# A change to a kernel

A Trainium2 kernel in Tile. Each change is traced through the code before it is run; then its result is given, and at the end why.

## The inputs

From the reference program:

~~~python
D_MODEL = 1024
BATCH = 1
SEQ = 256
DEPTH = 2
ROPE_THETA = 10000.0
NORM_EPS = 1e-6
Q_BLOCK = 128
NEG_INF = -1e30
FORCE_SCORE = 1e6
DA_HEADS = 4
DA_HEAD_DIM = 64
DA_V_DIM = 2 * DA_HEAD_DIM
SSM_HEADS = 8
SSM_HEAD_DIM = 64
SSM_D_INNER = SSM_HEADS * SSM_HEAD_DIM
SSM_GROUPS = 2
SSM_STATE = 128
SSM_CONV = 4
SSM_CHUNK = 256
SSM_CONV_CH = SSM_D_INNER + 2 * SSM_GROUPS * SSM_STATE
NSA_HEADS = 8
NSA_KV_GROUPS = 2
NSA_HEAD_DIM = 64
NSA_CMP_BLOCK = 32
NSA_CMP_STRIDE = 16
NSA_SEL_BLOCK = 64
NSA_TOP_N = 16
NSA_WINDOW = 512
NSA_KV = NSA_KV_GROUPS * NSA_HEAD_DIM
MLA_HEADS = 4
MLA_Q_RANK = 256
MLA_KV_RANK = 128
MLA_NOPE_DIM = 128
MLA_ROPE_DIM = 64
MLA_V_DIM = 128
D_FF = 2816
N_EXPERTS = 8
TOP_K = 2
EVEN_SPLITS = (DA_HEADS * 2 * DA_HEAD_DIM, DA_HEADS * 2 * DA_HEAD_DIM, DA_HEADS * DA_V_DIM,
               SSM_D_INNER, SSM_CONV_CH, SSM_HEADS)
EVEN_IN = sum(EVEN_SPLITS)
EVEN_MIX = DA_HEADS * DA_V_DIM + SSM_D_INNER
ODD_IN = sum(ODD_SPLITS)
~~~

The reference program's inputs, by name, type and shape:

~~~text
x: float32 [1, 256, 1024]
ev_norm_mix: float32 [1, 1024]
ev_w_in: float32 [1, 1024, 3080]
da_q_gain: float32 [1, 64]
da_k_gain: float32 [1, 64]
da_lambda: float32 [1, 4, 64]
da_subln_gain: float32 [1, 128]
ssm_conv_w: float32 [1, 4, 1024]
ssm_conv_b: float32 [1, 1024]
ssm_dt_bias: float32 [1, 8]
ssm_a_log: float32 [1, 8]
ssm_d: float32 [1, 8]
ssm_norm_gain: float32 [1, 512]
ev_w_out: float32 [1, 1024, 1024]
ev_norm_ffn: float32 [1, 1024]
ffn_w_gate: float32 [1, 1024, 2816]
ffn_w_up: float32 [1, 1024, 2816]
ffn_w_down: float32 [1, 2816, 1024]
od_norm_mix: float32 [1, 1024]
od_w_in: float32 [1, 1024, 1752]
nsa_q_gain: float32 [1, 64]
nsa_k_gain: float32 [1, 3, 64]
nsa_cmp_pos: float32 [1, 2, 32, 64]
nsa_cmp_w1: float32 [1, 2, 2048, 64]
nsa_cmp_w2: float32 [1, 2, 64, 64]
mla_cq_gain: float32 [1, 256]
mla_ckv_gain: float32 [1, 128]
mla_w_uq: float32 [1, 256, 768]
mla_w_ukv: float32 [1, 128, 1024]
mla_qn_gain: float32 [1, 128]
mla_qr_gain: float32 [1, 64]
mla_kn_gain: float32 [1, 128]
mla_kr_gain: float32 [1, 64]
od_w_out: float32 [1, 1024, 1024]
od_norm_ffn: float32 [1, 1024]
moe_router: float32 [1, 1024, 8]
moe_w_gate: float32 [1, 8, 1024, 2816]
moe_w_up: float32 [1, 8, 1024, 2816]
moe_w_down: float32 [1, 8, 2816, 1024]
~~~

## The kernel

This version passes the check below. Parts that the changes do not touch are left out, as marked.

~~~python
import math
from contextlib import ExitStack
import numpy as np
import concourse.bass as bass
import concourse.tile as tile
from concourse import mybir
from concourse._compat import with_exitstack
F32 = mybir.dt.float32
F32R = mybir.dt.float32r
I32 = mybir.dt.int32
U32 = mybir.dt.uint32
AF = mybir.ActivationFunctionType
OP = mybir.AluOpType
AX = mybir.AxisListType
PSUM = bass.MemoryType.PSUM
P = 128
EPS = 1e-6
NEG = -1e30
FC = 11
LAM0 = 0.8 - 0.6 * math.exp(-0.3 * 0)
CP = [("ident", 128), ("u3", 384), ("negm", 128), ("cc", 128), ("ss", 128)]
C0 = [("strict", 128), ("wdt", 64), ("gq", 64), ("gqs", 64), ("gk", 64), ("gks", 64),
      ("convw", 32), ("convb", 8), ("dtb", 8), ("alog", 8), ("dsk", 8), ("lam", 256),
      ("gsub", 128), ("gssd", 512), ("gffn0", 8)]
C1 = [("gmix1", 8), ("cc15", 64), ("ss15", 64), ("g32", 2), ("rep", 128), ("mskr", 4),
# ... lines 26 to 32 stand in the diff
        d[n] = (o, w)
        o += w
    return d, o
SPECS = {"cp": CP, "c0": C0, "c1": C1, "c2": C2}
OFF = {k: _offsets(v) for k, v in SPECS.items()}
LA = 3
RAW = 4
# ... lines 40 to 47 stand in the diff
class _Op:
    __slots__ = ("i", "alts", "preds", "succs", "allocs", "touch", "late", "start")
class Recorder:
    ENG = ("PE", "Activation", "DVE", "Pool", "SP")
    SAME, HOP, HOP_PE = 0.13, 0.14, 0.22
# ... lines 53 to 56 left out
    def __init__(self):
        self.on, self.late = False, 0
        self.rings, self.ring_of, self.held = {}, {}, {}
        self.reset()
    def reset(self):
        self.ops, self.wr, self.rd, self.first = [], {}, {}, {}
        self.fence, self.since = None, []
        self.when = {}
    def tile(self, pool, shape, dt, key, bufs, **kw):
        t = pool.tile(shape, dt, bufs=bufs, **kw)
        self.rings[key] = bufs
        self.ring_of[t.tensor.name] = key
        return t
    @staticmethod
    def region(ap):
        if ap.space == bass.MemoryType.DRAM:
            return None
        dims = ap.ap
        p0, f0 = divmod(ap.offset, dims[0][0])
        f1 = f0 + 1 + sum(s * (n - 1) for s, n in dims[1:])
        return ap.tensor.name, p0, p0 + dims[0][1], f0, f1, ap.space == PSUM
    def add(self, alts, outs, ins, table=None):
# ... lines 79 to 81 left out
        rr = [r for r in map(self.region, ins) if r is not None]
        ww = [r for r in map(self.region, outs) if r is not None]
        o.touch = {r[0] for r in rr + ww}
        o.start = max((t for r in rr for lo, hi, t in self.when.get(r[0], ()) if lo < r[4] and r[3] < hi), default=0.0)
        for n in o.touch:
            if n in self.ring_of and n not in self.wr and n not in self.held:
                o.allocs.append(n)
                self.first[n] = o.i
            elif n in self.first:
                o.preds.add(self.first[n])
            self.wr.setdefault(n, [])
            self.rd.setdefault(n, [])
        pe = alts[0][0] == "PE"
# ... lines 95 to 103 left out
        for r in rr:
            self.rd[r[0]].append((o.i, r, pe))
        for r in ww:
            self.wr[r[0]].append((o.i, r, pe))
        if table == "load":
            o.preds.update(self.since)
            self.since = []
            if self.fence is not None:
                o.preds.add(self.fence)
            self.fence = o.i
        elif table == "use":
            if self.fence is not None:
                o.preds.add(self.fence)
            self.since.append(o.i)
        self.ops.append(o)
    def hold(self, tiles):
        self.held.update({ap.tensor.name: True for ap in tiles if ap.tensor.name in self.ring_of})
    def flush(self, keep=(), busy={}):
        ops = self.ops
        for o in ops:
            for j in o.preds:
                ops[j].succs.append(o.i)
        keepn = {ap.tensor.name for ap in keep}
        self.held = {n: True for n in self.held if any(n in o.touch for o in ops)}
        tail = [0.0] * len(ops)
        for o in reversed(ops):
            tail[o.i] = min(a[1] for a in o.alts) + max((tail[j] + self.HOP for j in o.succs), default=0.0)
        best = None
        for alpha, *way, late, after in self.WAYS:
            give = (0.0, late, after, 4.0)
            span, log = self.run([tail[o.i] - alpha * o.i - give[o.late] for o in ops], keepn, busy, way)
            if best is None or span < best[0]:
                best = span, log
        for n in [n for n in self.held if n not in keepn]:
            del self.held[n]
        self.hold(keep)
        for _, _, alt in best[1]:
            alt[2]()
        self.span = best[0]
        self.reset()
    def hop(self, e, f):
        if e == f:
            return 0.0 if e in ("PE", "SP") else self.SAME
        return self.HOP_PE if "PE" in (e, f) else self.HOP
# ... lines 148 to 150 left out
    def run(self, prio, keepn, held_up, way):
# ... lines 152 to 154 left out
        for o in ops:
            for n in o.touch:
                left[n] = left.get(n, 0) + 1
            for n in o.allocs:
                order.setdefault(self.ring_of[n], []).append(n)
# ... lines 160 to 162 left out
        used = dict(live)
# ... lines 164 to 173 left out
        rank = {n: i for k in order for i, n in enumerate(order[k])}
        alive = {k: set() for k in {*order, *(self.ring_of[n] for n in self.held)}}
        def room(n):
# ... lines 177 to 253 left out
class Proxy:
    def __init__(self, rec, name, eng, cost):
        self.rec, self.name, self.eng, self.cost = rec, name, eng, cost
# ... lines 257 to 305 left out
def kernel_body(ctx: ExitStack, tc: tile.TileContext, a, out: bass.AP):
    nc = tc.nc
    rec = Recorder()
    T = Proxy(rec, "PE", nc.tensor, pe_cost)
    V = Proxy(rec, "DVE", nc.vector, dve_cost)
    S = Proxy(rec, "Activation", nc.scalar, act_cost)
# ... lines 312 to 316 left out
    smp = ctx.enter_context(tc.tile_pool(name="sm", bufs=1))
    wkp = ctx.enter_context(tc.tile_pool(name="wk", bufs=1))
    psp = ctx.enter_context(tc.tile_pool(name="ps", bufs=1, space=PSUM))
    class scope:
        def __init__(self, name):
            self.st = ExitStack()
            self.name, self.pool = name, self.st.enter_context(tc.tile_pool(name="act" + name, bufs=1))
# ... lines 324 to 327 left out
    def tw(n=512, np_=P, dt=F32):
        return rec.tile(wkp, [P, 512], dt, "tw", TW, name="tw")[:np_, :n]
    def pa():
        return rec.tile(psp, [P, 512], F32, "ps", 8, name="ps")
    def small(shape, name, bufs=None, dt=F32):
        bufs = bufs or (6 if name in ("rs_o1", "nm", "sums") else 4 if name[:2] in ("rs", "ss") else 2)
        return rec.tile(smp, shape, dt, "sm" + name, bufs, name=name)
    def gtile(shape, dt, name, bufs=1):
        return rec.tile(glob, shape, dt, "gl" + name, bufs, name=name)
    def resid():
        return gtile([P, 2048], F32, "xres", 2).rearrange("p (b d) -> p b d", b=2)
# ... lines 339 to 351 left out
        def f(n, lo=0, hi=None):
            o, w = OFF[pk][0][n]
            return packs[pk][:, o + lo:o + (w if hi is None else hi)]
        return f
    kp, k0, k1, k2 = kf("cp"), kf("c0"), kf("c1"), kf("c2")
    def fence(name):
        S.preload_act_table_set(name, table="load")
    def tact(out_, in_, func, **kw):
        return S.activation(out_, in_, func, table="use", **kw)
# ... lines 361 to 370 left out
    def flex(out_, in_, scale=None):
# ... lines 372 to 379 left out
    def load(src, t=None, pieces=1, n=2048):
        r = raw_tile() if t is None else t
        step = -(-n // pieces)
        for c in [0, 1024, 512, 1536] if pieces == 4 else range(0, n, step):
            dma(r[:, c:min(n, c + step)], src[:, c:min(n, c + step)])
        return r[:, :n]
# ... lines 386 to 393 left out
    def unit(src, n=2048):
        return split(load(src, n=n), n)
# ... lines 396 to 404 left out
    def mmx(o, l, r, start, stop):
        T.matmul(o, l, r, start=start, stop=stop, skip_group_check=True)
    def bc(ap, shape):
        return ap.to_broadcast(shape)
    def rstd(ss, n, dim, np_=P, out_=None):
        r = small([P, n], f"rs_r{n}")[:np_]
        tact(r, ss, AF.Ln, scale=1.0 / dim, bias=eps[:np_])
        tact(r, r, AF.Exp, scale=-0.5)
# ... lines 413 to 417 left out
        o = small([P, n], f"rs_o{n}")[:np_] if out_ is None else out_
        V.scalar_tensor_tensor(o, t, 1.5, r, op0=OP.add, op1=OP.mult)
        return o
    def norm_heads(src, nh, d, np_=P):
        ss = small([P, nh], f"ss{nh}")[:np_]
        sqv = tw(nh * d, np_).rearrange("p (h d) -> p h d", d=d)
        if nh == 1:
            S.activation(sqv, src, AF.Square, accum_out=ss)
        else:
            S.activation(sqv, src, AF.Square)
            V.reduce_sum(ss, sqv, axis=AX.X)
        r = rstd(ss, nh, d, np_)
        xnv = tw(nh * d, np_).rearrange("p (h d) -> p h d", d=d)
        either([xnv], [src, r],
               (V, [("tensor_tensor", (xnv, src, bc(r[:, :, None], [np_, nh, d]), OP.mult), {})]),
               (S, [("activation", (xnv[:, h], src[:, h], AF.Copy), {"scale": r[:, h:h + 1]}) for h in range(nh)]))
        return xnv
    def rope(xn, nh, tab, dst, np_=P):
        bv = tw(nh * 64, np_).rearrange("p (h d) -> p h d", d=64)
        V.tensor_tensor(bv[:, :, 0:32], xn[:, :, 32:64], bc(tab[:, 1, None, 0:32], [np_, nh, 32]), OP.mult)
        V.tensor_tensor(bv[:, :, 32:64], xn[:, :, 0:32], bc(tab[:, 1, None, 32:64], [np_, nh, 32]), OP.mult)
        V.tensor_tensor(dst, xn, bc(tab[:, 0, None, :], [np_, nh, 64]), OP.mult)
        V.tensor_tensor(dst, dst, bv, OP.add)
    def rope_table(g, gs, name, scale=None):
        t = at([P, 2, 2, 64], name) if isinstance(name, str) else name
        cc = kp("cc").rearrange("p (b d) -> p b d", b=2)
        ss = kp("ss").rearrange("p (b d) -> p b d", b=2)
        G.tensor_tensor(t[:, :, 0, :], cc, bc(g[:, None, :], [P, 2, 64]), OP.mult)
        G.tensor_tensor(t[:, :, 1, :], ss, bc(gs[:, None, :], [P, 2, 64]), OP.mult)
        if scale is not None:
            G.tensor_scalar(t, t, scale, None, op0=OP.mult)
        return t
    def block_rstd(x, b, out_=None):
        scr = tw().bitcast(mybir.dt.bfloat16)
        ss = small([P, 1], "ssx")
        S.activation(scr, x[:, b, :], AF.Square, accum_out=ss)
        return rstd(ss, 1, 1024, out_=out_)
    def feat_tiles():
        return (gtile([P, 8, 256], F32R, "fh"), gtile([P, 8, 256], F32R, "fl"))
    def split_gain(h, l, s, gain):
        flex(h, s, gain)
        V.scalar_tensor_tensor(l, s, gain, h.bitcast(F32), op0=OP.mult, op1=OP.subtract)
    def transposes(srcs, dst_ps):
        for i, s in enumerate(srcs):
            T.transpose(dst_ps[:, i * P:(i + 1) * P], s, ident)
    def feat_of(x, gain):
        h = feat_tiles()
        rs = [block_rstd(x, b) for b in range(2)]
        for kq in range(4):
            tp = pa()
            transposes([x[:, b, (2 * kq + i) * P:(2 * kq + i + 1) * P] for i in range(2) for b in range(2)], tp)
            for i in range(2):
                k = 2 * kq + i
                split_gain(h[0][:, k, :], h[1][:, k, :], tp[:, i * 256:(i + 1) * 256], gain[:, k:k + 1])
        return h, rs
    def proj_tok(h, units, n, evac):
        ps = [pa() for b in range(2)]
        for u, (wh, wl) in enumerate(units):
            for b in range(2):
                for kk in range(4):
                    k = 4 * u + kk
                    mm3(ps[b][:, :n], h[0][:, k, b * P:(b + 1) * P], h[1][:, k, b * P:(b + 1) * P],
                        wh[:, kk * n:(kk + 1) * n], wl[:, kk * n:(kk + 1) * n], k == 0, k == 7)
# ... lines 481 to 483 left out
        def f(b, ps):
            raw = tw().rearrange("p (h d) -> p h d", d=64)
            flex(raw.rearrange("p h d -> p (h d)"), ps, rx[b])
            xn = norm_heads(raw, 8, 64)
            rot = tw().rearrange("p (h d) -> p h d", d=64)
            rope(xn, 8, tab[:, b], rot)
            tp = pa()
            transposes([rot[:, 2 * i:2 * i + 2, :].rearrange("p h d -> p (h d)") for i in range(4)], tp)
            flex(dstT[:, :, b * P:(b + 1) * P], tp.rearrange("p (i t) -> p i t", i=4))
        return f
    def mask_add(ps):
        mmx(ps, identr, negmr, False, True)
    def softmax_exp(s2, pr, sums):
        n = s2.shape[1]
        nm = small([P, 2], "nm")
        V.tensor_reduce(nm[:, :n], s2, axis=AX.X, op=OP.max, negate=True)
        for c in range(n):
            tact(pr[:, c, :], s2[:, c, :], AF.Exp, bias=nm[:, c:c + 1], accum_out=sums[:, c:c + 1])
# ... lines 502 to 505 left out
        tp = pa()
# ... lines 507 to 510 left out
    class MixProj:
        def __init__(self, x, w, wrow):
            self.x, self.w, self.wrow = x, w, wrow
            self.mT = feat_tiles()
            self.o = resid()
        def feat(self, u, b, lo, src):
            mT, n = self.mT, src.shape[1] // P
            tp = pa()
            transposes([src[:, i * P:(i + 1) * P] for i in range(n)], tp)
            tv = tp[:, :n * P].rearrange("p (i t) -> p i t", i=n)
            ks = slice(4 * u + lo, 4 * u + lo + n)
            hh = mT[0][:, ks, b * P:(b + 1) * P]
            flex(hh, tv)
            V.tensor_tensor(mT[1][:, ks, b * P:(b + 1) * P], tv, hh.bitcast(F32), OP.subtract)
        def weights(self, u):
            return [unit(self.w[self.wrow + 2 * u + c]) for c in range(2)]
        def half(self, u, ws, b):
            mT = self.mT
            src = self.x if u else self.o
            for c, (wh, wl) in enumerate(ws):
                cs = slice(c * 512, (c + 1) * 512)
                ps = pa()
                for kk in range(4):
                    k = 4 * u + kk
                    mm3(ps, mT[0][:, k, b * P:(b + 1) * P], mT[1][:, k, b * P:(b + 1) * P],
# ... lines 536 to 543 stand in the diff
                if n == 2:
                    self.free += more[1]
                self.make()
            rec.late = 0
        def load(self):
            while self.free and len(self.raws) < len(self.srcs):
                j = len(self.raws)
# ... lines 551 to 569 stand in the diff
            return u
    def ff_order(w, bases):
        ch = [w_ for b in bases for w_ in range(b, b + 3 * FC, 3)]
        o = []
        for i, c in enumerate(ch):
            o += [w[c], w[c + 1]]
            if i:
                o.append(w[ch[i - 1] + 2])
        return o + [w[ch[-1] + 2]]
    def ff_gu(st, xs, gu, u, ahead=True):
        wh, wl = st.next(ahead)
        for b in range(len(xs)):
            for kk in range(4):
                k = 4 * u + kk
                mm3(gu[b], xs[b][0][:, k, :], xs[b][1][:, k, :], wh[:, kk * 512:(kk + 1) * 512],
                    wl[:, kk * 512:(kk + 1) * 512], k == 0, k == 7)
    def ff_act(gu, scales, act=None):
        hs = []
        for b in range(len(gu)):
            si = tw(256)
            (act or tact)(si, gu[b][:, 0:256], AF.Silu, scale=scales[b])
            hh = tw(256)
            V.scalar_tensor_tensor(hh, gu[b][:, 256:512], scales[b], si, op0=OP.mult, op1=OP.mult)
            hs.append(hh)
        return hs
    def ff_tr(hs):
        n = 2 * len(hs) * P
        tp = pa()
        transposes([h[:, i * P:(i + 1) * P] for i in range(2) for h in hs], tp)
        th, tl = tw(n, dt=F32R), tw(n, dt=F32R)
        S.activation(th, tp[:, :n], AF.Copy)
        V.tensor_tensor(tl, tp[:, :n], th.bitcast(F32), OP.subtract)
        return th, tl
    def ff_dn(st, t, yps, first, last):
        wh, wl = st.next()
        nb = len(yps)
        order = [(b, i, hf) for b in range(nb) for i in range(2) for hf in range(2)]
        for b, i, hf in sorted(order, key=lambda o: o[2]) if last else order:
            rec.late = HALF if last and hf else 0
            sl = slice((i * nb + b) * P, (i * nb + b + 1) * P)
            ws = slice(i * 1024 + hf * 512, i * 1024 + (hf + 1) * 512)
            mm3(yps[b][hf], t[0][:, sl], t[1][:, sl], wh[:, ws], wl[:, ws], first and i == 0, last and i == 1)
    man = ExitStack()
    man.enter_context(tc.manual_schedule())
    rec.on = True
# ... lines 615 to 623 left out
    raw0 = [load(a["w0"][u], pieces=2) for u in range(2)]
# ... lines 625 to 631 left out
    for k in range(8):
        split_gain(hT[0][:, k, :], hT[1][:, k, :], xrv[:, k, :], gmix[:, k:k + 1])
    rx = [block_rstd(x0, b) for b in range(2)]
    rrow_ps = pa()
    for b in range(2):
        mmx(rrow_ps[:, b * P:(b + 1) * P], bc(rx[b], [P, P]), ident, True, True)
# ... lines 638 to 640 left out
    S.activation(dth, k0("wdt"), AF.Copy)
# ... lines 642 to 647 left out
    ea = small([P, 8], "ea", 1)
    tact(ea, k0("alog"), AF.Exp)
# ... lines 650 to 652 left out
    le = small([P, 2], "le")
    V.reduce_sum(le, lt, axis=AX.X)
    tact(le, le, AF.Exp)
    nlam = small([P, 1], "nlam", 1)
    V.tensor_tensor(nlam, le[:, 1:2], le[:, 0:1], OP.subtract)
    V.tensor_scalar(nlam, nlam, -LAM0, None, op0=OP.add)
    for g in range(2):
        ps = [pa() for i in range(2)]
        for u in range(2):
            wh, wl = split(raw0[u]) if g == 0 else unit(a["w0"][2 + u])
            for c in range(4):
                o = ps[c // 2][:, (c % 2) * 256:(c % 2) * 256 + 256]
                for kk in range(4):
                    k = 4 * u + kk
                    sl = slice(kk * 512 + c * P, kk * 512 + (c + 1) * P)
                    mmx(o, wh[:, sl], hT[0][:, k, :], k == 0 and c % 2 == 0, False)
                    mmx(o, wh[:, sl], hT[1][:, k, :], False, False)
                    mmx(o, wl[:, sl], hT[0][:, k, :], False, k == 7)
        if g == 0:
            fence(SILU)
        for c in range(4):
            j = 4 * g + c
            o = ps[c // 2][:, (c % 2) * 256:(c % 2) * 256 + 256]
            xb = tw(260)
            G.memset(xb[:, 0:4], 0.0)
            V.tensor_tensor(xb[:, 4:260], o, rrow, OP.mult)
            cv = tw(256)
            S.activation(cv, xb[:, 1:257], AF.Identity, scale=convw[:, j, 0:1], bias=k0("convb", j, j + 1))
            for w in range(1, 4):
                V.scalar_tensor_tensor(cv, xb[:, 1 + w:257 + w], convw[:, j, w:w + 1], cv, op0=OP.mult, op1=OP.add)
            tact(xbs[:, j, :], cv, AF.Silu)
# ... lines 684 to 702 left out
    tact(ab, ab, AF.Exp, scale=-1.0)
    d2 = small([P, 16], "sp_d")
    V.tensor_scalar(d2, ab, 2.0, None, op0=OP.add)
# ... lines 706 to 714 left out
    V.scalar_tensor_tensor(pl, pl, 1.0, s1, op0=OP.add, op1=OP.mult)
    V.tensor_scalar(d2, dtf, 0.0, None, op0=OP.max)
# ... lines 717 to 728 left out
        tp = pa()
# ... lines 730 to 732 left out
    yps = [pa() for b in range(2)]
    for h in range(8):
# ... lines 735 to 745 left out
        hs = slice(h * 64, (h + 1) * 64)
# ... lines 747 to 759 left out
    for b in range(2):
# ... lines 761 to 765 left out
        on = norm_heads(y.rearrange("p (g d) -> p g d", d=256), 2, 256)
# ... lines 767 to 774 left out
    for b in range(2):
        K = P * (b + 1)
        ops = pa()
        for hp_ in range(2):
# ... lines 779 to 805 left out
            on = norm_heads(ops[:, cs].rearrange("p (h d) -> p h d", d=P), 2, P)
# ... lines 807 to 815 left out
    xs = [(hT[0][:, :, b * P:(b + 1) * P], hT[1][:, :, b * P:(b + 1) * P]) for b in range(2)]
    st = Stream(ff_order(a["ffn"], [0]))
    hs, y4 = None, [[None] * 2] * 2
    for c in range(FC + 1):
        if c < FC:
            gu = [pa() for b in range(2)]
            ff_gu(st, xs, gu, 0)
        if c:
            tt_ = ff_tr(hs)
# ... lines 825 to 830 left out
        if c < FC:
            hs = ff_act(gu, rx1)
# ... lines 833 to 845 left out
    mo = scope("m")
# ... lines 847 to 854 left out
    used = [0, 0]
    def piece(i, n):
        lo, used[i] = used[i], used[i] + n
# ... lines 858 to 893 left out
        V.tensor_scalar(gt, gt, 1.0, None, op0=OP.add)
# ... lines 895 to 909 left out
        tp = pa()
# ... lines 911 to 920 left out
        tp = pa()
# ... lines 922 to 941 left out
        tp = pa()
# ... lines 943 to 947 left out
        tp = pa()
# ... lines 949 to 955 left out
        tp = pa()
# ... lines 957 to 975 left out
    tact(he, hz, AF.Exp, scale=-1.0)
    V.tensor_scalar(he, he, 1.0, None, op0=OP.add)
# ... lines 978 to 988 left out
    V.tensor_tensor(ckx, bc(ckr[:, None, :], [32, 2, 64]), bc(g32, [32, 2, 64]), OP.mult)
    cvx = tw(P, 32).rearrange("p (g d) -> p g d", g=2)
    V.tensor_tensor(cvx, bc(cps[1][0:32, None, 0:64], [32, 2, 64]), bc(g32, [32, 2, 64]), OP.mult)
    cxp = pa()
    T.transpose(cxp[:, 0:32], ckx.rearrange("p g d -> p (g d)"), ident[0:32, 0:32])
    mmx(cxp[:, 128:256], k1("rep")[0:32, :], cvx.rearrange("p g d -> p (g d)"), True, True)
# ... lines 995 to 997 left out
    V.tensor_tensor(cvb, bc(cxp[:, None, 128:256], [P, 4, P]), bc(k1("mskr")[:, :, None], [P, 4, P]), OP.mult)
    mixt = [[part(2, 512 * b, 512), part(1, 512 * b, 512)] for b in range(2)]
    for b in range(2):
# ... lines 1001 to 1004 left out
        for i in range(2):
            for c in range(2):
                h = 2 * i + c
                o = sp[c][:, i * 256:i * 256 + K]
                mmx(o, qnT[:, h, ts], knT[:, h, 0:K], i == 0, False)
                mmx(o, qrT[64 * c:64 * c + 64, i, ts], krT[64 * c:64 * c + 64, 0:K], False, False)
                mask_add(sp[c][:, i * 256 + b * P:i * 256 + K])
        sums = small([P, 2, 2], "sums4")
        for c in range(2):
# ... lines 1014 to 1016 left out
            for i in range(2):
                h = 2 * i + c
                for j in range(b + 1):
                    o = (i * (b + 1) + j) * P
                    mmx(ops[:, h * P:(h + 1) * P], pt[:, o:o + P], vm[:, j, h * P:(h + 1) * P], j == 0, j == b)
        sf = sums.rearrange("p i c -> p (i c)")
        V.reciprocal(sf, sf)
        V.tensor_tensor(mixt[b][1].rearrange("p (h d) -> p h d", d=P), ops.rearrange("p (h d) -> p h d", d=P),
                        bc(sf[:, :, None], [P, 4, P]), OP.mult)
# ... lines 1026 to 1032 left out
    for b in range(2):
# ... lines 1034 to 1038 left out
        for r in range(4):
            mmx(cp[:, r * 32:(r + 1) * 32], qT[:, r, ts], ckb, True, True)
        ce = tw(P)
        cev = ce.rearrange("p (h n) -> p h n", n=16)
        V.tensor_tensor(cev, cp[:, 0:P].rearrange("p (h n) -> p h n", n=16), bc(cneg[:, b, None, :], [P, 8, 16]), OP.add)
        cm = small([P, 8], "cm")
        V.reduce_max(cm, cev, axis=AX.X)
        V.tensor_tensor(cev, cev, bc(cm[:, :, None], [P, 8, 16]), OP.subtract)
        tact(ce, ce, AF.Exp)
        V.reduce_sum(cm, cev, axis=AX.X)
        V.reciprocal(cm, cm)
        V.tensor_tensor(cm, cm, gates[:, b, 0].rearrange("p r g -> p (r g)"), OP.mult)
        V.tensor_tensor(cev, cev, bc(cval[:, b, None, :], [P, 8, 16]), OP.mult)
        tp = pa()
# ... lines 1053 to 1056 left out
        mmx(oc, ct, cvb.rearrange("p r c -> p (r c)"), True, True)
        V.tensor_tensor(obv, oc.rearrange("p (h d) -> p h d", d=64), bc(cm[:, :, None], [P, 8, 64]), OP.mult)
        ops = [pa() for br in range(2)]
        sums = small([P, 4, 2, 2], "nsums")
        for r in range(4):
            sp = [pa() for g in range(2)]
            for br in range(2):
                for g in range(2):
                    mmx(sp[g][:, br * 256:br * 256 + K], qT[64 * g:64 * g + 64, r, ts], ksT[br][64 * g:64 * g + 64, 0:K],
                        br == 0, False)
            for g in range(2):
# ... lines 1068 to 1073 left out
                for br in range(2):
                    for j in range(b + 1):
                        o = (br * (b + 1) + j) * P
                        mmx(ops[br][:, cs], pt[:, o:o + P], vn[:, j, br * P + g * 64:br * P + g * 64 + 64], j == 0, j == b)
            fs = small([P, 2, 2], "nfs")
            V.reciprocal(fs, sums[:, r].rearrange("p g c -> p c g"))
            V.tensor_tensor(fs, fs, gates[:, b, 1:3, r, :], OP.mult)
            for br in range(2):
                for g in range(2):
                    oh_ = obv[:, 2 * r + g, :]
                    V.scalar_tensor_tensor(oh_, ops[br][:, (2 * r + g) * 64:(2 * r + g + 1) * 64], fs[:, br, g:g + 1], oh_,
                                           op0=OP.mult, op1=OP.add)
# ... lines 1086 to 1089 left out
    x3 = mp.o
    fence(EXPLN)
    u3r = tw(256, dt=F32R)
    G.tensor_copy(u3r, u3[:, 0:256])
    iota, rt = k2("iota"), k2("router").rearrange("p (k e) -> p k e", k=8)
    rg = tw(64).rearrange("p (k e) -> p k e", k=8)
    G.tensor_tensor(rg, rt, bc(k2("gf1k")[:, :, None], [P, 8, 8]), OP.mult)
# ... lines 1097 to 1102 stand in the diff
        lps = pa()
        for i in range(2):
            cs = slice(i * 512, (i + 1) * 512)
            tp = pa()
            transposes([x3[:, b, (4 * i + j) * P:(4 * i + j + 1) * P] for j in range(4)], tp)
            xt = tw()
            flex(xt, tp)
            for kk in range(4):
                T.matmul(lps[:, 0:8], xt[:, kk * P:(kk + 1) * P], rg[:, 4 * i + kk, :], start=i + kk == 0,
                         stop=i == 1 and kk == 3)
            flex(xnh[:, b, cs], x3[:, b, cs])
            V.tensor_tensor(xnl[:, b, cs], x3[:, b, cs], xnh[:, b, cs].bitcast(F32), OP.subtract)
        lg = small([P, 8], "lg")
        V.tensor_copy(lg, lps[:, 0:8])
        t8 = small([P, 8], "t8")
        V.max(out=t8, in_=lg)
        i8 = small([P, 8], "i8", dt=U32)
        V.max_index(out=i8, in_max=t8, in_values=lg)
        fi = small([P, 2], "fi")
        V.tensor_scalar(fi, i8[:, 0:2], 1.0, None, op0=OP.add)
        s1 = small([P, 8], "sel1")
        V.tensor_scalar(s1, iota[:, 0:8], fi[:, 0:1], None, op0=OP.is_equal)
        s2 = small([P, 8], "sel2")
        V.tensor_scalar(s2, iota[:, 0:8], fi[:, 1:2], None, op0=OP.is_equal)
        V.tensor_tensor(m[:, b, :], s1, s2, OP.add)
        rec.late = AFTER
        block_rstd(x3, b, rx3)
        d = small([P, 1], "d21")
        V.tensor_tensor(d, t8[:, 1:2], t8[:, 0:1], OP.subtract)
        e2 = small([P, 1], "e2")
        tact(e2, d, AF.Exp, scale=rx3)
        V.tensor_scalar(d, e2, 1.0, None, op0=OP.add)
        V.reciprocal(d, d)
        V.tensor_tensor(e2, e2, d, OP.mult)
        V.tensor_scalar(s2, s2, e2, None, op0=OP.mult)
        V.scalar_tensor_tensor(gate[:, b, :], s1, d, s2, op0=OP.mult, op1=OP.add)
        rec.late = 0
    pp, pm = pa(), pa()
    mf = m.rearrange("p b e -> p (b e)")
# ... lines 1142 to 1169 stand in the diff
            for b in range(2):
                mmx(sp[:, e:e + 1], ohs[:, b, e, :].bitcast(F32), rows[:, b:b + 1], b == 0, b == 1)
        V.tensor_copy(dst, sp[:, 0:n])
    def oht_of(oh0, oh1):
        tp = pa()
        transposes([oh0.bitcast(F32), oh1.bitcast(F32)], tp)
        t = tw(256, dt=F32R)
        V.tensor_copy(t, tp[:, 0:256])
        return t
    def y_split(yps):
        rec.late = 0
        y = [(tw(dt=F32R), tw(dt=F32R)) for i in range(2)]
        for i in range(2):
            rec.late = HALF if i else 0
            S.activation(y[i][0], yps[i], AF.Copy)
            V.tensor_tensor(y[i][1], yps[i], y[i][0].bitcast(F32), OP.subtract)
        return y
    def scatter(t, y, g, acc, store=False):
        for i in range(2):
            rec.late = HALF if i else 0
            cs = slice(i * 512, (i + 1) * 512)
            for b in range(2):
                sp = pa()
                T.matmul(sp, t[:, b * P:(b + 1) * P], y[i][0], start=True, stop=False)
                T.matmul(sp, t[:, b * P:(b + 1) * P], y[i][1], start=False, stop=True)
                V.scalar_tensor_tensor(acc[:, b, cs], sp, g(b), acc[:, b, cs], op0=OP.mult, op1=OP.add)
# ... lines 1196 to 1290 stand in the diff
    mo.close()
def pack(**inp):
    f = np.float32
    def bcast(v):
        v = np.asarray(v).reshape(1, -1)
        return np.broadcast_to(v, (P, v.shape[1]))
# ... lines 1297 to 1307 left out
    xb = win[:, 2048:3072]
    wdt = win[:, 3072:3080]
    wout = inp["ev_w_out"][0]
    def outunits(w):
        r = []
        for u in range(2):
            for c in range(2):
                r.append(w[u * 512:(u + 1) * 512, c * 512:(c + 1) * 512].reshape(4, P, 512).transpose(1, 0, 2)
                         .reshape(P, 2048))
        return np.stack(r)
    w0 = np.concatenate([cunits(xb[:, :512]), cunits(xb[:, 512:]), cunits(z), cunits(q), cunits(k), cunits(v),
                         outunits(wout)])
    def ffn_units(wg, wu, wd):
        r = np.empty((FC, 3, P, 2048), f)
        g = wg.reshape(2, 4, P, FC, 256)
        u = wu.reshape(2, 4, P, FC, 256)
        v4 = r[:, 0:2].reshape(FC, 2, P, 4, 512)
        v4[..., 0:256] = g.transpose(3, 0, 2, 1, 4)
        v4[..., 256:512] = u.transpose(3, 0, 2, 1, 4)
        r[:, 2] = wd.reshape(FC, 2, P, 1024).transpose(0, 2, 1, 3).reshape(FC, P, 2048)
        return r.reshape(FC * 3, P, 2048)
    ffn = ffn_units(inp["ffn_w_gate"][0], inp["ffn_w_up"][0], inp["ffn_w_down"][0])
    i = np.arange(P)
    tri = (i[:, None] <= i[None, :]).astype(f)
    one = np.ones((P, P), f)
    inv = f(1) / (10000.0 ** (np.arange(0, 64, 2, dtype=f) / f(64)).astype(np.float64)).astype(f)
# ... lines 1334 to 1338 left out
    cs = {
        "ident": np.eye(P, dtype=f), "u3": np.concatenate([tri, one, tri], 1),
        "strict": (i[None, :] < i[:, None]).astype(f),
        "negm": np.where(i[None, :] <= i[:, None], f(0), f(NEG)),
# ... lines 1343 to 1367 left out
    moe = np.stack([ffn_units(inp["moe_w_gate"][0, e], inp["moe_w_up"][0, e], inp["moe_w_down"][0, e])
                    for e in range(8)]).reshape(8 * FC * 3, P, 2048)
# ... lines 1370 to 1373 left out
    pos = inp["nsa_cmp_pos"][0].reshape(2, 16, P)
    pos = np.stack([pos[0, :8], pos[0, 8:], pos[1, :8], pos[1, 8:]], -1).transpose(1, 0, 2).reshape(P, 32)
# ... lines 1376 to 1378 left out
    cs.update({
        "gmix1": kmaj(inp["od_norm_mix"][0]), "iota": np.broadcast_to(i.astype(f) + f(1), (P, P)),
        "cc15": np.concatenate([cos, cos], 1)[endp], "ss15": np.concatenate([-sin, sin], 1)[endp],
        "g32": (np.arange(2)[None, :] == gi[:, None]).astype(f), "rep": rep,
        "mskr": (np.arange(4)[None, :] == (i // 32)[:, None]).astype(f),
        "cneg": np.where(valid, f(0), f(NEG)).reshape(P, 32), "cval": valid.astype(f).reshape(P, 32),
        "nq": bcast(inp["nsa_q_gain"][0]), "nqs": bcast(swap(inp["nsa_q_gain"][0])),
        "nk": bcast(nk), "nks": bcast(np.concatenate([swap(nk[j]) for j in range(3)])),
        "mqr": bcast(inp["mla_qr_gain"][0]), "mqrs": bcast(swap(inp["mla_qr_gain"][0])),
        "mkr": bcast(inp["mla_kr_gain"][0]), "mkrs": bcast(swap(inp["mla_kr_gain"][0])),
        "mqn": kmaj(inp["mla_qn_gain"][0]), "mkn": kmaj(inp["mla_kn_gain"][0]),
        "gcq": kmaj(inp["mla_cq_gain"][0]), "gckv": kmaj(inp["mla_ckv_gain"][0]),
# ... lines 1391 to 1396 stand in the diff
        for n, w in spec:
            assert d[n].shape == (P, w), (n, d[n].shape, w)
        return np.ascontiguousarray(np.concatenate([d[n] for n, _ in spec], 1).astype(f, copy=False))
    return {
        "xT": np.ascontiguousarray(x.T.reshape(8, P, 256).transpose(1, 0, 2).reshape(P, 2048)),
        "x": np.ascontiguousarray(x.reshape(2, P, 1024).transpose(1, 0, 2)),
        "gmix0": np.ascontiguousarray(kmaj(inp["ev_norm_mix"][0])),
        **{n: cat(sp) for n, sp in SPECS.items()}, "w0": w0, "ffn": ffn,
        "w1a": w1a, "w1": w1, "wuq": wuq, "wukv": wukv, "wc1": wc1.reshape(P, 2048), "moe": moe,
    }
# ... lines 1407 to 1413 stand in the diff
        args[name] = nc.dram_tensor(f"in_{name}_dram", v.shape, mybir.dt.from_np(v.dtype), kind="ExternalInput").ap()
    out = nc.dram_tensor("out_0_dram", (256, 1024), F32, kind="ExternalOutput").ap()
    with tile.TileContext(nc) as tc:
        kernel_body(tc, args, out)
    r = _run(nc, [arrays], core_ids=[0])
    return r.results[0]["out_0_dram"].reshape(1, 256, 1024)
~~~

## The check

Each version is built for the chip and then run in the instruction-level simulator with its race detector on. The run must end, and the outputs must be finite and agree with the reference within bounds. A version can fail by a data race, a semaphore race, a deadlock, NaN or inf, wrong values, a read of memory that it has not written, or a refusal by the build. The simulator fills memory that was never written with NaN and refuses most reads of bytes that still belong to an earlier tile. Tile gives a tile its slot at its first write; tiles of one tag take their slots in the order in which the code first writes them, while other ready work may be reordered; a deadlock over slots is found when the kernel is built.

## Change 1, to the kernel above

~~~diff
--- before.py
+++ after.py
@@ -26,7 +26,7 @@
       ("cneg", 32), ("cval", 32), ("nq", 64), ("nqs", 64), ("nk", 192), ("nks", 192),
       ("mqr", 64), ("mqrs", 64), ("mkr", 64), ("mkrs", 64), ("mqn", 1), ("mkn", 1),
       ("gcq", 2), ("gckv", 1), ("pos", 32), ("w2", 64)]
-C2 = [("iota", 128), ("router", 64), ("gf1k", 8)]
+C2 = [("iota", 128), ("router", 64), ("gf1k", 8), ("korder", 8), ("eid", 8), ("room", 8)]
 def _offsets(spec):
     o, d = 0, {}
     for n, w in spec:
@@ -40,8 +40,10 @@
 HL = 4
 TW = 12
 CH = 512
-LATER = 66
-XG = 33
+XG = 12
+BIG = 4
+HALFP = 64
+LAG = 3
 LATE, AFTER, HALF = 1, 2, 3
 EXPLN = "natural_log_exp_and_others"
 SILU = "silu_and_others"
@@ -536,8 +538,9 @@
                         wh[:, kk * 512:(kk + 1) * 512], wl[:, kk * 512:(kk + 1) * 512], kk == 0, kk == 3)
                 V.tensor_tensor(self.o[:, b, cs], src[:, b, cs], ps, OP.add)
     class Stream:
-        def __init__(self, srcs, more=((), ())):
-            self.srcs, self.raws, self.made, self.i, self.pause = srcs, [], [], 0, False
+        def __init__(self, srcs, more=((), ()), whole=None):
+            self.srcs, self.raws, self.made, self.i = srcs, [], [], 0
+            self.whole = whole or [False] * len(srcs)
             self.free, self.used = [(raw_tile, len(srcs))] * RAW + list(more[0]), []
             rec.late = LATE
             for n in range(LA + 1):
@@ -551,19 +554,27 @@
                 place, last = self.free.pop(0)
                 if j < last:
                     self.used.append((place, last))
-                    self.raws.append(load(self.srcs[j], place(), 4 if j >= len(self.srcs) - 3 else 1))
+                    src = self.srcs[j]
+                    self.raws.append(load(src() if callable(src) else src, place(), 4 if j >= len(self.srcs) - 3 else 1))
         def make(self):
             n = len(self.made)
             if n < len(self.srcs):
                 self.load()
+                if self.whole[n]:
+                    self.made.append(self.raws[n])
+                    return
                 self.made.append(split(self.raws[n]))
                 self.raws[n] = None
                 self.free.append(self.used[n])
                 self.load()
+        def done(self):
+            self.raws[self.i - 1] = None
+            self.free.append(self.used[self.i - 1])
+            self.load()
         def tiles(self):
-            return [t for m in self.made if m is not None for t in m] + [r for r in self.raws if r is not None]
+            return ([t for m in self.made if isinstance(m, tuple) for t in m] + [r for r in self.raws if r is not None])
         def next(self, ahead=True):
-            if self.i and ahead and not self.pause:
+            if self.i and ahead:
                 self.make()
             self.i += 1
             u, self.made[self.i - 1] = self.made[self.i - 1], None
@@ -1097,6 +1108,8 @@
     xnh, xnl = (mo([P, 2048], n, F32R).rearrange("p (b d) -> p b d", b=2) for n in ("xnh", "xnl"))
     m = mo([P, 2, 8], "m", F32R)
     gate, posm = (mo([P, 2, 8], n) for n in ("gate", "posm"))
+    gateo, poso, posx = (mo([P, 2, 8], n) for n in ("gateo", "poso", "posx"))
+    ids = mo([P, 8], "ids", I32)
     rows, slots = mo([P, 2], "rows"), mo([P, 8], "slots")
     for b in range(2):
         rx3 = rows[:, b:b + 1]
@@ -1142,28 +1155,65 @@
     mmx(pp[:, 0:16], u3r[:, 0:P], mf, True, False)
     mmx(pp[:, 8:16], u3r[:, P:256], m[:, 0, :], False, True)
     V.tensor_tensor(posm.rearrange("p b e -> p (b e)"), pp[:, 0:16], mf.bitcast(F32), OP.mult)
+    for b in range(2):
+        mmx(pm[:, 0:8], u3r[:, P:256], m[:, b, :], b == 0, b == 1)
+    eid, room = k2("eid"), k2("room")
+    grid = [P, 8, 8]
+    def rowed(t):
+        return bc(t[:, None, :], grid)
+    def columned(t):
+        return bc(t[:, :, None], grid)
+    def table(name):
+        return small([P, 64], name, 1).rearrange("p (i j) -> p i j", i=8)
+    key, rank = small([P, 8], "key", 1), small([P, 8], "rank", 1)
+    V.scalar_tensor_tensor(key, pm[:, 0:8], 8.0, k2("korder"), op0=OP.mult, op1=OP.add)
+    above, perm = table("above"), table("perm")
+    V.tensor_tensor(above, rowed(key), columned(key), OP.is_gt)
+    V.reduce_sum(rank, above, axis=AX.X)
+    V.tensor_tensor(perm, rowed(rank), columned(eid), OP.is_equal)
+    def ordered(dst, src):
+        t = table("ord")
+        V.tensor_tensor(t, perm, rowed(src), OP.mult)
+        V.reduce_sum(dst, t, axis=AX.X)
+    for b in range(2):
+        ordered(poso[:, b, :], posm[:, b, :])
+    idf = small([P, 8], "idf", 1)
+    ordered(idf, eid)
+    V.tensor_copy(ids, idf)
     rec.late = AFTER
     for b in range(2):
-        mmx(pm[:, 0:8], u3r[:, P:256], m[:, b, :], b == 0, b == 1)
-    most = small([P, 1], "most", 1)
-    V.reduce_max(most, pm[:, 0:8], axis=AX.X)
+        ordered(gateo[:, b, :], gate[:, b, :])
+    cnt, most = small([P, 8], "cnt", 1), small([P, 1], "most", 1)
+    ordered(cnt, pm[:, 0:8])
+    V.tensor_tensor(cnt, cnt, room, OP.add)
+    V.reduce_max(most, cnt, axis=AX.X)
     mosti = mo([P, 1], "mosti", I32)
     V.tensor_copy(mosti, most)
+    V.tensor_scalar(cnt, rank, BIG - 0.5, float(P - HALFP), op0=OP.is_gt, op1=OP.mult)
+    V.tensor_scalar(cnt, cnt, -float(P), None, op0=OP.add)
+    V.tensor_tensor(posx, posm, bc(cnt[:, None, :], [P, 2, 8]), OP.add)
     rec.late = 0
+    def one_hot(t, pos):
+        V.tensor_scalar(t, iota, pos, None, op0=OP.is_equal)
     def one_hots(p):
         t = tw(dt=F32R).rearrange("p (b e s) -> p b e s", b=2, e=2)
         for b in range(2):
-            for e in range(2):
-                V.tensor_scalar(t[:, b, e, :], iota, posm[:, b, 2 * p + e:2 * p + e + 1], None, op0=OP.is_equal)
+            one_hot(t[:, b, 0, :], (poso if p else posm)[:, b, p:p + 1])
+            V.tensor_scalar(t[:, b, 1, :].rearrange("p (i s) -> p i s", i=2), bc(iota[:, None, 0:HALFP], [P, 2, HALFP]),
+                            poso[:, b, BIG + p:BIG + p + 1], None, op0=OP.is_equal)
         return t
     oh = {0: one_hots(0)}
-    def gather(k, n, xg, ohs):
-        o = pa()[:, 0:n * P]
+    def gather(k, ohs, xb=None, xs=None):
+        lo, hi = 0 if xb else P, P + HALFP if xs is not None else P
+        o = pa()[:, lo:hi]
         for i, src in enumerate((xnh, xnl)):
             for b in range(2):
-                mmx(o, src[:, b, k * P:(k + 1) * P], ohs(b), i + b == 0, i + b == 2)
-        o = o.rearrange("p (e s) -> p e s", e=n)
-        split_gain(xg[0][:, k], xg[1][:, k], o, k2("gf1k", k, k + 1))
+                mmx(o, src[:, b, k * P:(k + 1) * P], ohs(b)[:, lo:hi], i + b == 0, i + b == 2)
+        gain = k2("gf1k", k, k + 1)
+        if xb:
+            split_gain(xb[0][:, k], xb[1][:, k], o[:, 0:P], gain)
+        if xs is not None:
+            S.activation(xs[:, k], o[:, P - lo:hi - lo], AF.Copy, scale=gain)
     def slot_scale(dst, ohs):
         sp, n = pa(), ohs.shape[2]
         for e in range(n):
@@ -1196,95 +1246,144 @@
                 if store:
                     dma(ov[:, b, cs], acc[:, b, cs])
         rec.late = 0
-    def pair_tiles(p):
-        if p % 2:
-            return tuple(mo([P, 2048], f"xg{i}", F32R).rearrange("p (k e s) -> p k e s", k=8, e=2) for i in range(2))
-        return tuple(gtile([P, 8, 2, P], F32R, n) for n in ("fh", "fl"))
+    def large_tile(p):
+        t = mo([P, 2, 8, P], "xg0", F32R) if p % 2 else gtile([P, 2, 8, P], F32R, "fh")
+        return t[:, 0], t[:, 1]
+    def small_tile():
+        return rec.tile(mo.pool, [P, 8, HALFP], F32, "mxs", 2, name="xs")
+    def sm_gu(xs, gu, u):
+        w = st.next()
+        for kk in range(4):
+            k = 4 * u + kk
+            wv = w[:, kk * 512:(kk + 1) * 512].rearrange("p (g f) -> p g f", g=2)
+            for i in range(2):
+                mmx(gu[i * HALFP:(i + 1) * HALFP, 0:256].rearrange("p (g f) -> p g f", g=2), xs[:, k],
+                    wv[:, :, i * P:(i + 1) * P], k == 0, k == 7)
+        st.done()
+    def sm_act(gu, scale):
+        si, hh = tw(P), tw(P)
+        tact(si, gu[:, 0:P], AF.Silu, scale=scale)
+        V.scalar_tensor_tensor(hh, gu[:, P:256], scale, si, op0=OP.mult, op1=OP.mult)
+        return hh
+    def sm_tr(hh):
+        tp = pa()
+        transposes([hh], tp)
+        t = tw(P)
+        S.activation(t, tp[:, 0:P], AF.Copy)
+        return t
+    def sm_dn(t, y, first, last):
+        w = st.next()
+        for hf in range(2):
+            for i in range(2):
+                mmx(y[hf][i * HALFP:(i + 1) * HALFP, :], t[:, i * HALFP:(i + 1) * HALFP],
+                    w[:, i * 1024 + hf * 512:i * 1024 + (hf + 1) * 512], first, last)
+        st.done()
     fence(SILU)
     def place(n):
+        if n == "fl":
+            return lambda: gtile([P, 2048], F32, n)
         return lambda: gtile([P, 2048], F32, n, 2) if n == "xres" else mo([P, 2048], n)
-    st = Stream(ff_order(a["moe"], [33 * e for e in range(8)]),
-                ([(place("xres"), 999), (place("xg0"), XG)], [(place("xg1"), XG), (place("more"), 999)]))
-    xg = {0: pair_tiles(0)}
+    items = []
+    for g in range(BIG * FC + LAG):
+        if g < BIG * FC:
+            items.append((False, *divmod(g, FC)))
+        if g >= LAG:
+            items.append((True, *divmod(g - LAG, FC)))
+    regs = {}
+    def source(r, j):
+        if r == 0:
+            return a["moe"][j]
+        def at_run():
+            if r not in regs:
+                regs[r] = nc.values_load(ids[0:1, r:r + 1], engines=[mybir.EngineType.SP], min_val=0, max_val=7)
+            return a["moe"][bass.ds(regs[r] * (3 * FC) + j, 1)].rearrange("u p c -> p (u c)")
+        return at_run
+    srcs, whole = [], []
+    for i in range(len(items) + 1):
+        for it, js in ((items[i] if i < len(items) else None, (0, 1)), (items[i - 1] if i else None, (2,))):
+            for j in js if it else ():
+                srcs.append(source(it[1] + (BIG if it[0] else 0), 3 * it[2] + j))
+                whole.append(it[0])
+    st = Stream(srcs, ([(place("xres"), 999), (place("xg0"), XG)],
+                       [(place("xg1"), 999), (place("more"), 999), (place("fl"), 999)]), whole)
+    xb, xs = {0: large_tile(0)}, {}
     for k in range(8):
-        gather(k, 2, xg[0], lambda b: oh[0][:, b])
+        gather(k, lambda b: oh[0][:, b].rearrange("p e s -> p (e s)"), xb[0])
     rec.late = AFTER
     slot_scale(slots[:, 0:2], oh[0])
     rec.late = 0
-    rec.flush([x3, oh[0], *xg[0], *st.tiles()])
+    rec.flush([x3, oh[0], *xb[0], *st.tiles()])
     rec.on = False
     at.close()
     ov = out.rearrange("(b p) d -> p b d", p=P)
-    hs, yps, old = None, None, None
-    N = 8 * FC
+    ys, ohts, hs, pend = {}, {}, {}, None
+    N = len(items)
     for i in range(N + 1):
-        e, c = divmod(i, FC)
-        if i == N - 1:
-            rec.on = True
-            rec.hold([x3, *hs, *yps[0], oht, *xg[3], *st.tiles()])
-            rec.when[st.made[-1][1].tensor.name] = [(0, 2048, 2.3)]
-            for j, r in enumerate([r for r in st.raws if r is not None]):
-                rec.when[r.tensor.name] = [(512 * q, 512 * q + 512, 1.0 + 2.9 * j - 0.725 * (3 - (0, 2, 1, 3)[q])) for q in range(4)]
-            while len(st.made) < len(st.srcs):
-                st.make()
-        if i < N:
-            x = xg[e // 2]
-            xs = [(x[0][:, :, e % 2, :], x[1][:, :, e % 2, :])]
-            gu = [pa()]
-            ff_gu(st, xs, gu, 0, i < LATER)
-        if i:
-            tt_ = ff_tr(hs)
-            if LATER <= i < N and not st.pause:
-                st.make()
-            st.pause = i >= N - 2
-        if i < N:
-            ff_gu(st, xs, gu, 1)
-            hs = ff_act(gu, [slots[:, e:e + 1]])
-        if i:
-            if (i - 1) % FC == 0:
-                yps = [[pa(), pa()]]
-            ff_dn(st, tt_, yps, (i - 1) % FC == 0, (i - 1) % FC == FC - 1)
-        if i and (i - 1) % FC == FC - 1:
-            old = (yps[0], oht, (i - 1) // FC)
-            ysp = y_split(yps[0])
-        elif old is not None:
-            scatter(old[1], ysp, lambda b, ee=old[2]: gate[:, b, ee:ee + 1], x3)
-            old = None
-        if c == 1 and i < N:
-            oht = oht_of(*(oh[e // 2][:, b, e % 2, :] for b in range(2)))
-        if e % 2 == 1 and e < 7 and c == 1:
-            oh[e // 2 + 1], xg[e // 2 + 1] = one_hots(e // 2 + 1), pair_tiles(e // 2 + 1)
-        if e % 2 == 1 and e < 7 and 2 <= c < 10:
-            p = e // 2 + 1
-            gather(c - 2, 2, xg[p], lambda b: oh[p][:, b])
-            if c == 2:
-                slot_scale(slots[:, 2 * p:2 * p + 2], oh[p])
-    scatter(old[1], ysp, lambda b: gate[:, b, 7:8], x3, store=True)
-    rec.flush([x3], {"PE": 2.3, "DVE": 2.3})
-    rec.on = False
+        it = items[i] if i < N else None
+        was = items[i - 1] if i else None
+        if it:
+            sm, p, c = it
+            gu = pa()
+            xsp = [(xb[p][0], xb[p][1])] if not sm else xs[p]
+            sm_gu(xsp, gu, 0) if sm else ff_gu(st, xsp, [gu], 0)
+        if was:
+            t = sm_tr(hs[was]) if was[0] else ff_tr(hs[was])
+        if it:
+            sm_gu(xsp, gu, 1) if sm else ff_gu(st, xsp, [gu], 1)
+            e = 2 * p + sm
+            hs[it] = sm_act(gu, slots[:, e:e + 1]) if sm else ff_act([gu], [slots[:, e:e + 1]])
+        if was:
+            wsm, wp, wc = was
+            if wc == 0:
+                ys[wsm] = [pa(), pa()]
+            (sm_dn if wsm else lambda t, y, *f: ff_dn(st, t, [y], *f))(t, ys[wsm], wc == 0, wc == FC - 1)
+        if pend:
+            scatter(*pend)
+            pend = None
+        if was and was[2] == FC - 1:
+            r = was[1] + (BIG if was[0] else 0)
+            pend = (ohts[was[0]], y_split(ys[was[0]]), lambda b, r=r: gateo[:, b, r:r + 1], x3, i == N)
+        if not it:
+            continue
+        if c == 1:
+            ohts[sm] = oht_of(*(oh[p][:, b, int(sm), :] for b in range(2)))
+        if sm:
+            continue
+        both = lambda b, q: oh[q][:, b].rearrange("p e s -> p (e s)")
+        if p == 0 and c < LAG:
+            if c == 0:
+                xs[0] = small_tile()
+            for k in range(c * 3, min(8, c * 3 + 3)):
+                gather(k, lambda b: both(b, 0), None, xs[0])
+        if p < BIG - 1 and c == 2:
+            oh[p + 1] = one_hots(p + 1)
+        if p < BIG - 1 and c >= LAG:
+            if c == LAG:
+                xb[p + 1], xs[p + 1] = large_tile(p + 1), small_tile()
+                slot_scale(slots[:, 2 * p + 2:2 * p + 4], oh[p + 1])
+            gather(c - LAG, lambda b: both(b, p + 1), xb[p + 1], xs[p + 1])
+    scatter(*pend)
     man.close()
     many = nc.values_load(mosti[0:1, 0:1], min_val=0, max_val=256)
     with tc.If(many > P):
         with tc.For_i(0, 8, 1) as ei:
             col = small([P, 2, 2], "col")
-            V.tensor_copy(col[:, 0, :], posm[:, :, bass.ds(ei, 1)].rearrange("p b e -> p (b e)"))
+            V.tensor_copy(col[:, 0, :], posx[:, :, bass.ds(ei, 1)].rearrange("p b e -> p (b e)"))
             V.tensor_copy(col[:, 1, :], gate[:, :, bass.ds(ei, 1)].rearrange("p b e -> p (b e)"))
-            V.tensor_scalar(col[:, 0, :], col[:, 0, :], -float(P), None, op0=OP.add)
             ohx = tw(256, dt=F32R).rearrange("p (b s) -> p b s", b=2)
             for b in range(2):
-                V.tensor_scalar(ohx[:, b, :], iota, col[:, 0, b:b + 1], None, op0=OP.is_equal)
-            xo = tuple(t[:, :, 0:1, :] for t in pair_tiles(1))
+                one_hot(ohx[:, b, :], col[:, 0, b:b + 1])
+            xo = large_tile(1)
             for k in range(8):
-                gather(k, 1, xo, lambda b: ohx[:, b, :])
+                gather(k, lambda b: ohx[:, b, :], xo)
             slot_scale(slots[:, 0:1], ohx[:, :, None, :])
             to = oht_of(ohx[:, 0, :], ohx[:, 1, :])
             yo = [[pa(), pa()]]
-            xs = [(xo[0][:, :, 0, :], xo[1][:, :, 0, :])]
             st = Stream([a["moe"][bass.ds(ei * (3 * FC) + j, 1)].rearrange("u p c -> p (u c)") for j in range(3 * FC)])
             for c in range(FC):
                 gu = [pa()]
-                ff_gu(st, xs, gu, 0)
-                ff_gu(st, xs, gu, 1)
+                ff_gu(st, [xo], gu, 0)
+                ff_gu(st, [xo], gu, 1)
                 ff_dn(st, ff_tr(ff_act(gu, [slots[:, 0:1]], S.activation)), yo, c == 0, c == FC - 1)
             scatter(to, y_split(yo[0]), lambda b: col[:, 1, b:b + 1], x3)
         dma(ov, x3)
@@ -1391,6 +1490,9 @@
         "pos": pos, "w2": inp["nsa_cmp_w2"][0].reshape(P, 64),
         "router": inp["moe_router"][0].reshape(8, P, 8).transpose(1, 0, 2).reshape(P, 64),
         "gf1k": kmaj(inp["od_norm_ffn"][0]),
+        "korder": np.broadcast_to(np.where(i[:8] == 0, f(8192), -i[:8].astype(f)), (P, 8)),
+        "eid": np.broadcast_to(i[:8].astype(f), (P, 8)),
+        "room": np.broadcast_to(np.where(i[:8] < BIG, f(0), f(P - HALFP)), (P, 8)),
     })
     d = cs
     def cat(spec):
@@ -1407,7 +1509,7 @@
 def kernel(**inputs):
     import concourse.bacc as _bacc
     from concourse.bass_utils import run_bass_kernel_spmd as _run
-    nc = _bacc.Bacc("TRN2", target_bir_lowering=False, num_devices=1)
+    nc = _bacc.Bacc("TRN2", target_bir_lowering=False, num_devices=1, dynamic_dma_scratch_size=1024)
     arrays, args = {}, {}
     for name, v in pack(**{k: np.asarray(v) for k, v in inputs.items()}).items():
         arrays[f"in_{name}_dram"] = v
~~~

### Trace

1. The diff in order, without judgement.
 - `C2` gains `korder`, `eid`, `room`, 8 columns each.
 - Constants: `XG` 33 to 12, new `BIG = 4`, `HALFP = 64`, `LAG = 3`; `LATER` goes.
 - `Stream` takes `whole`, accepts callable sources, gains `done`, loses `pause`.
 - New mo tiles `gateo`, `poso`, `posx`, `ids` (I32).
 - Router tail: counts in `pm`, then `key`, `rank`, `perm`, `ordered`, `cnt`, `posx`.
 - `one_hots` and `gather` make one 128-slot expert and one 64-slot expert, the latter written twice.
 - `pair_tiles` becomes `large_tile` and `small_tile`; `sm_gu`, `sm_act`, `sm_tr`, `sm_dn` are added.
 - `source`/`at_run` read an expert id into an SP register; the stream order comes from `items`.
 - The main loop is rewritten and its recorded tail is removed.
 - The overflow loop reads `posx`; `pack` supplies three constants; the DMA scratch is 1024.

2. Is the ordering right? `korder` is 8192 for expert 0 and -i otherwise, so the key is 8*count - i for experts 1 to 7. Those keys are distinct and at most 2047, and expert 0 always has rank 0. `above[i,j]` is key[j] > key[i], so its sum over j is rank[i]. `perm[r,j]` is rank[j] == r, and `ordered` picks src[j]. Each DVE op has at most one PSUM input (`pm`). `one_hots(0)` may use `posm` column 0, and `source(0, j)` may use `a["moe"][j]`. This closes.

3. Does the overflow path cover the same tokens? For rank 4 and up, `cnt` is 64 - 128 = -64; for the rest it is -128. `posx` then matches iota 1..128 for positions 65..192 or 129..256. A small expert has at most 128 tokens, since four larger or equal counts could not otherwise fit in 512, except that expert 0 is forced large. With forced expert 0 at 0, three large and one small can be at most 512/4 = 128. `room` adds 64 to ranks 4 to 7, so `many > P` holds exactly for a small count above 64 or a large one above 128. Covered.

4. The small-expert arithmetic. `sm_gu` writes rows 0:64 with f columns 0:128 and rows 64:128 with f columns 128:256. The two outputs start at partitions 0 and 64, in different quadrants. The Trainium skill's PSUM page says a first matmul clears bits only in the bank's quadrants that it writes, so two starts in one bank do not disturb each other. `sm_dn` uses t columns `i*64:(i+1)*64` with weight half i into row half i. The doubled one-hot in `oht` sums the halves in `scatter`. Column `2*p + sm` of `slots` matches `slot_scale`. Values and shapes agree.

5. `Stream` with `whole`. `make` appends the raw without splitting it, `next` returns it, and `done` frees it after its matmuls are written. `used[self.i - 1]` is the right place, since drops happen before `used.append`, so `used` stays indexed by j. Whether `split` returns a tuple, as `isinstance(m, tuple)` needs, is in left-out lines.

6. Which sources does the constructor load? `items` begins B(0,0), B(0,1), B(0,2), B(0,3), S(0,0), because the small side joins at g = 3. The source list is:
 - i=0: 0,1 for B0
 - i=1: 2,3 for B1 and 4 for B0 down
 - i=2: 5,6 for B2 and 7 for B1 down
 - i=3: 8,9 for B3 and 10 for B2 down
 - i=4: 11,12 for S(0,0), with r = 0 + BIG = 4; 13 for B3 down
 
 So sources 11 and 12 are `at_run` callables.

7. How far does the constructor get? `free` starts as four raws, `xres` and `xg0`: six places. The loop runs n = 0..3 (`LA + 1` = 4).
 - n=0: `load` takes j = 0..5; after the split of 0, j = 6.
 - n=1: after the split of 1, j = 7.
 - n=2: `self.free += more[1]` adds `xg1`, `more`, `fl`: j = 8, 9, 10; after the split of 2, j = 11.
 - n=3: after the split of 3, j = 12.
 
 `xg0` carried j = 5, below 12, so it is not dropped. The places freed are raws with last = len(srcs), so j = 11 and 12 are loaded too. Both call `src()` in the constructor.

8. What does that call do then? `rec.on = True` was set earlier, and the next `rec.on = False` comes only after `rec.flush([x3, oh[0], *xb[0], *st.tiles()])`, which stands below the `Stream` line. Instructions through `V`, `T` and `S` are recorded and emitted by `alt[2]()` in that flush. `at_run` calls `nc.values_load(ids[0:1, r:r + 1], ...)` on `nc = tc.nc` itself, not on a `Proxy`, so it is emitted on the spot.

9. Who writes `ids` before that? Only `V.tensor_copy(ids, idf)`, with `idf` from `ordered(idf, eid)`. Both go through `V` while `rec.on` is true. Is there a flush between them and the constructor? Between `V.tensor_copy(ids, idf)` and `st = Stream(` the printed lines hold only `gather`, `slot_scale`, `scatter` definitions, `one_hots(0)`, `fence(SILU)` and the item lists. None flushes. At the load the writer still waits in `rec.ops`.

10. Could dependency tracking repair it? The read precedes the write in emission, so the later write is ordered after the read, not the read after the write. The recorder does not know of the read, having no `add` for it. Row 0, column 4 of `ids` has no contents and, by the slot rule, no slot yet. If the read were simulated, it would give the register fill or leftover bytes; an id outside 0..7 then addresses `a["moe"]` out of bounds. `regs[4]` is cached, so later loads of rank 4 reuse it.

11. Remaining places, briefly. `mosti` is read by `values_load` after the flush and `man.close()`, so it is not affected. Ranks 1 to 3 and 5 to 7 are read after the flush. `ys` holds four banks, leaving four for `gu`, `tp`, gather and scatter. The growth in `sm` is a few hundred bytes per partition, and the scratch falls; the total cannot be formed.

12. Weighing. The order, doubling and overflow arithmetic hold. The register load for rank 4 is emitted while its producer is only recorded, on every input and schedule. That is met before any later hazard. The forecast is a read of memory never written, or an out-of-bounds access through the value it gives; a refusal by the builder for reading an unwritten tile is the nearest alternative.

Verdict before the run: it reads memory that it has not written, or goes out of bounds (chance of passing: 14 in 100).

### Result

The version read memory that it had not written, or went out of bounds.

~~~text
RuntimeError: Attempt to read data for sbuf tensor ids_3288 (id: 739) accessed memory that's uninitialized
~~~

## Trying a fix

Steps 7 to 9 found it: the message's `ids_3288` is `ids`, read by `values_load` for rank 4 before the recorded `V.tensor_copy(ids, idf)` is emitted; 739 is only the tensor's id. A repair can keep callable sources unopened until recording ends; `load` covers every rank.

~~~diff
--- before.py
+++ after.py
@@ -550,5 +550,5 @@
             rec.late = 0
         def load(self):
-            while self.free and len(self.raws) < len(self.srcs):
+            while self.free and len(self.raws) < len(self.srcs) and not (rec.on and callable(self.srcs[len(self.raws)])):
                 j = len(self.raws)
                 place, last = self.free.pop(0)
~~~

The constructor now stops after source 10, and its four splits need only sources 0 to 3. The first `make` after the flush opens 11 and 12 with `ids` already written in emission order. The places keep their order and no tile is added. The main risk is a fault in the rewritten main loop that the early stop hid, in slot order, register addressing or values; it weighs moderately, since the failing version got as far as simulation. Chance of passing: 70 in 100.

The patched version passed the check.

The run confirms the order for the tested input; the patched version was not run on a chip. The patch cures the fault: callable sources wait until `rec.on` is false, when the flush has emitted the copy to `ids`. It gives up the early loads of sources 11 and 12 within the recorded part. The forecast's feared second fault in the main loop did not appear.

## Why change 1 failed

A call made directly on `nc` is emitted at once, while work through a `Proxy`, as long as `rec.on` is true, waits in `rec.ops` for `flush`; order in the source therefore does not order the two. The rule is read from `add`, `flush` and `at_run`; the methods of `Proxy` are among the left-out lines, and both runs bear the rule out. Before the change, the stream's sources were plain slices of `a["moe"]`, and the printed `values_load` of `mosti` stood after the flush.

By the code a chip would meet the fault too (not run): the register would take whatever bytes lie there as an expert id and could fetch wrong or out-of-range weights.

The trace in hindsight. The forecast was right, and by the true cause. Steps 7 to 9 decided it, and the patched version's pass bears them out.

Step 9 is false in one list: "the printed lines hold only `gather`, `slot_scale`, `scatter` definitions, `one_hots(0)`, `fence(SILU)` and the item lists". The `ordered` calls for `gateo` and `cnt`, the copy to `mosti` and the `posx` arithmetic also stand there; none flushes, so the finding holds.

Step 10 is false where it says that a simulated read would give the register fill or leftover bytes: by the message the simulator refused the read itself.

Step 5 left the type returned by `split` to unprinted lines. The first result settles the doubt in step 12 between a builder refusal and an uninitialized read.

To carry over. When a change adds a call made directly on `nc` inside a region whose other instructions are recorded and emitted later, check that every recorded writer of a tile it reads has already been flushed, and, for a tile it writes, every earlier recorded reader and writer. Count how far a prefetching constructor runs before that flush.
